# A change to a kernel

A Trainium2 kernel in Tile for eight cores. Each change is traced through the code before it is run; then its result is given, and at the end why.

## The inputs

From the reference program:

~~~python
D_MODEL = 1024
BATCH = 1
SEQ = 2048
DEPTH = 1
CHUNK = 64
D_MIX = D_MODEL
M_WIDTH = D_MIX // 2
M_HEADS = 4
M_HEAD_DIM = M_WIDTH // M_HEADS
M_CONV = 4
F_WIDTH = D_MIX // 4
F_HEADS = 4
F_HEAD_DIM = F_WIDTH // F_HEADS
Q_BLOCK = 128
C_WIDTH = D_MIX - M_WIDTH - F_WIDTH
C_GROUPS = 4
C_KERNEL = 31
RMS_EPS = 1e-6
LN_EPS = 1e-5
IN_WIDTHS = (M_WIDTH, M_WIDTH, M_WIDTH, M_WIDTH, M_WIDTH, M_HEADS, M_HEADS,
             F_WIDTH, F_WIDTH, F_WIDTH, F_WIDTH, F_HEADS,
             C_WIDTH, C_WIDTH, C_WIDTH)
D_IN = 5 * M_WIDTH + 2 * M_HEADS + 4 * F_WIDTH + F_HEADS + 3 * C_WIDTH
kernel_name = "hybrid_mlstm_fox_conformer_adaln"
_first_inputs = setup_float32
_narrow_inputs = setup_float32
~~~

## The kernel

This version passes the check below. Parts that the changes do not touch are left out, as marked.

~~~python
import math
from concourse import mybir
import concourse.bass as bass
AF = mybir.ActivationFunctionType
ALU = mybir.AluOpType
AX = mybir.AxisListType
BF = mybir.dt.bfloat16
F32 = mybir.dt.float32
NEG = -1.0e30
GROUPS = [list(range(8))]
def input_shard_spec():
    ax = ("core_a", "core_b", "hbm")
    return {"w_ada": (None, None, ax), "b_ada": (None, ax)}
def kernel(tc, ins, outs):
    nc = tc.nc
    V, S, P, T = nc.vector, nc.scalar, nc.gpsimd, nc.tensor
    pid = nc.partition_id()
    hf = pid % 2
    hd = pid // 2
    x, w_in, b_in = ins["x"][0], ins["w_in"][0], ins["b_in"]
    w_ada, b_ada = ins["w_ada"][0], ins["b_ada"]
    w_out = ins["w_out"][0]
# ... lines 23 to 25 left out
    ds = bass.ds
    from contextlib import ExitStack
    with ExitStack() as es:
# ... lines 29 to 31 left out
        dram = es.enter_context(tc.tile_pool(name="dr", bufs=1, space=bass.MemoryType.DRAM))
        def sb(shape, dt, name, **kw):
            return pool.tile(shape, dt, name=name, **kw)
        def psA(name, dt=F32, shape=None):
            return pA.tile(shape or ([128, 512] if dt == F32 else [128, 1024]), dt, name=name, tag="A")
        def psB(name, shape=None):
            return pB.tile(shape or [128, 2, 512], F32, name=name, tag="B")
        R1 = sb([19, 128], BF, "R1")
        nc.scalar.dma_start(out=R1[0:8, :], in_=ins["c"][0].rearrange("(k p) -> k p", p=128))
# ... lines 41 to 76 stand in the diff
        rowu = sb([1, 2304], BF, "rowu", tag="rB")
        nc.scalar.dma_start(out=rowt[:, 0:NB], in_=b_in[0:1, :])
        nc.scalar.dma_start(out=rowu[:, 0:256], in_=ins["c_dw_b"][0:1, :])
        nc.scalar.dma_start(out=rowu[:, 256:512], in_=ins["c_ln_g"][0:1, :])
        nc.scalar.dma_start(out=rowu[:, 512:768], in_=ins["c_ln_b"][0:1, :])
        nc.scalar.dma_start(out=rowu[:, 768:1280], in_=ins["m_hn_g"][0:1, :])
# ... lines 83 to 87 left out
        brow = sb([1, 515], BF, "brow")
        crow = sb([1, 10, 128], BF, "crow")
        mcbr = sb([1, 256], BF, "mcbr")
        cw = sb([4, 2, 128], BF, "cw")
        dw2 = sb([31, 2, 64], BF, "dw2")
        def pick(dst, c0, n, w, j, row=None):
            V.tensor_copy(dst.rearrange("p (j w) -> p j w", w=w),
# ... lines 95 to 101 stand in the diff
            pick(cf[:, 0:256], 0, 512, 128, 2)
            pick(cf[:, 256:384], 2568, 256, 64, 2)
            for d in range(2):
                V.tensor_copy(crow[:, 3:6, d * 64:d * 64 + 64],
                              rowt[:, 3596:4364].rearrange("p (j n) -> p j n", n=256)[:, :, ds(hd * 64, 64)])
                V.tensor_copy(crow[:, 6:9, d * 64:d * 64 + 64],
                              rowu[:, 0:768].rearrange("p (j n) -> p j n", n=256)[:, :, ds(hd * 64, 64)])
            pick(cf[:, 1152:1280], 768, 512, 128, 1, rowu)
            pick(mcbr[:], 1280, 512, 128, 2, rowu)
            V.tensor_copy(cw[:], mcwt[:].rearrange("p (j n) -> p j n", n=512)[:, :, ds(hd * 128, 128)])
            for d in range(2):
                V.tensor_copy(dw2[:, d, :], dwwt[:, ds(hd * 64, 64)])
        ident = sb([128, 128], BF, "ident")
        identF = sb([128, 128], F32, "identF")
        for t in (ident, identF):
            P.memset(t[:], 0.0)
            P.affine_select(out=t[:], in_=t[:], compare_op=ALU.not_equal, fill=1.0, base=0,
                            pattern=[[-1, 128]], channel_multiplier=1)
# ... lines 120 to 122 left out
        P.affine_select(out=triu[:], in_=onesF[:], compare_op=ALU.is_ge, fill=0.0, base=0,
                        pattern=[[1, 128]], channel_multiplier=-1)
        mq = sb([128, 128], BF, "mq")
        mk = sb([128, 128], BF, "mk")
        zer = sb([128, 128], BF, "zer")
        V.memset(zer[:], 0.0)
        P.affine_select(out=mq[:], in_=zer[:], compare_op=ALU.is_ge, fill=NEG, base=0,
                        pattern=[[-1, 128]], channel_multiplier=1)
        P.affine_select(out=mk[:], in_=zer[:], compare_op=ALU.is_ge, fill=NEG, base=0,
                        pattern=[[1, 128]], channel_multiplier=-1)
        onesr = sb([1, 512], BF, "onesr")
# ... lines 134 to 141 left out
        hsel = sb([128, 3], F32, "hsel")
# ... lines 143 to 146 left out
        hfc, nhf, hmc = hsel[:, 0:1], hsel[:, 1:2], hsel[:, 2:3]
        lnc = sb([128, 1], F32, "lnc")
# ... lines 149 to 153 left out
        def rsqrt(dst, src, eps, w, p=128):
            P.tensor_scalar(out=dst, in0=src, scalar1=eps, scalar2=None, op0=ALU.add)
            P.tensor_tensor(dst, dst, mhalf[0:p, :].to_broadcast([p, w]), ALU.pow)
# ... lines 157 to 163 left out
        V.scalar_tensor_tensor(out=cs[:], in0=cth[:], scalar=1.0, in1=C1[:, 0:8], op0=ALU.add, op1=ALU.mult)
# ... lines 165 to 170 left out
        V.scalar_tensor_tensor(out=modl[:], in0=mps[:, 0:3], scalar=0.5, in1=C1[:, 16:19], op0=ALU.mult, op1=ALU.add)
        modA = sb([128, 8, 3], F32, "modA")
        with tc.collective(replica_groups=GROUPS, shared_outs=[modA[:]], sems=1) as cc:
            (recv,) = cc.sems
            inc = cc.remote_dma_broadcast_einops(modA[:], modl[:], remote_sem=recv, repeat="R p f -> S p R f")
            cc.wait_inc(recv, inc, acquire=[modA[:]])
        modf = modA[:].rearrange("p r f -> p (r f)")
        scl = sb([128, 8], F32, "scl")
        V.scalar_tensor_tensor(out=scl[:], in0=modf[:, 8:16], scalar=1.0, in1=C1[:, 8:16], op0=ALU.add, op1=ALU.mult)
        sft = modf[:, 0:8]
        ss = sb([128, 9], F32, "ss")
        rr = sb([128, 9], F32, "rr")
        junk = sb([128, 1024], BF, "junk")
        junk2 = sb([128, 1024], BF, "junk2")
        xn = sb([128, 8, 1024], BF, "xn", tag="xn")
# ... lines 186 to 191 stand in the diff
            else:
                V.scalar_tensor_tensor(out=junk2[0:n, :], in0=src, scalar=1.0, in1=src, op0=ALU.mult, op1=ALU.mult,
                                       accum_out=ss[0:n, i:i + 1])
        def apply_r(i, src, dst, n):
            V.tensor_scalar(out=dst, in0=src, scalar1=rr[0:n, i:i + 1], scalar2=32.0, op0=ALU.mult, op1=ALU.mult)
        def tposes(b):
            for k2 in range(4):
                tp = psA("tp", BF)
                for kk in range(2):
                    k = 2 * k2 + kk
                    for j in range(4):
                        T.transpose(tp[:, kk * 512 + j * 128:kk * 512 + j * 128 + 128],
                                    xn[:, b * 4 + j, k * 128:(k + 1) * 128], ident[:])
                for kk in range(2):
                    k = 2 * k2 + kk
                    if kk == 0:
                        V.tensor_scalar(out=hT[:, k, b, :], in0=tp[:, kk * 512:kk * 512 + 512], scalar1=scl[:, k:k + 1],
                                        scalar2=sft[:, k:k + 1], op0=ALU.mult, op1=ALU.add)
# ... lines 210 to 216 stand in the diff
                    sumsq(i, xs[:, i, :], 128)
# ... lines 218 to 233 stand in the diff
            T.matmul(ps[:, i:i + 1], lhsT=crow[:, i, :], rhs=onesr[:, 0:1], start=True, stop=True)
        for j in range(2):
            T.matmul(ps[:, 10 + 4 * j:14 + 4 * j], lhsT=cw[:, j, :], rhs=ident[0:4, 0:4], start=True, stop=True)
        T.matmul(ps[:, 32:63], lhsT=dw2[:].rearrange("p a b -> p (a b)"), rhs=ident[0:31, 0:31], start=True, stop=True)
        C2 = sb([128, 64], F32, "C2")
        V.tensor_copy(C2[:, 0:18], ps[:, 0:18])
        V.tensor_copy(C2[:, 32:63], ps[:, 32:63])
        c2 = lambda i: C2[:, i:i + 1]
        hb = sb([128, 4], F32, "hb")
        V.tensor_scalar(out=hb[:, 0:3], in0=C2[:, 7:10], scalar1=0.5, scalar2=None, op0=ALU.mult)
        V.tensor_scalar(out=hb[:, 3:4], in0=C2[:, 5:6], scalar1=0.5, scalar2=None, op0=ALU.mult)
# ... lines 245 to 310 stand in the diff
        for d0, r, c0, n in ((0, 0, 0, 4), (4, 1, 0, 8), (12, 0, 4, 4)):
            V.tensor_copy(X3[:, :, d0:d0 + n], GP[:, r, c0:c0 + n, :].rearrange("p c g -> p g c"))
        XF = X3[:, 1:3, :].rearrange("p g c -> p (g c)")
# ... lines 314 to 316 left out
        V.scalar_tensor_tensor(out=ga[:], in0=XF, scalar=-1.0, in1=XF, op0=ALU.mult, op1=ALU.min)
        S.preload_act_table_set("natural_log_exp_and_others")
        S.activation(gb[:], ga[:], AF.Exp)
        S.activation(gb[:], gb[:], AF.Ln, bias=1.0)
        V.scalar_tensor_tensor(out=lf[:], in0=XF, scalar=0.0, in1=gb[:], op0=ALU.min, op1=ALU.subtract)
# ... lines 322 to 343 left out
        V.tensor_scalar(out=ckF[k_, :], in0=aps[32:48, 0:128], scalar1=-1.0, scalar2=None, op0=ALU.mult)
# ... lines 345 to 355 left out
        V.tensor_scalar(out=cmD[:], in0=identF[0:16, 0:16], scalar1=Lc[:, 127:128], scalar2=None, op0=ALU.mult)
# ... lines 357 to 362 left out
        V.tensor_reduce(out=Pc[:], in_=cmD[:], op=ALU.add, axis=AX.X)
        ng = sb([16, 128], F32, "ng")
        V.tensor_scalar(out=ng[:], in0=Lc[:], scalar1=Pc[:], scalar2=-1.0, op0=ALU.max, op1=ALU.mult)
        Sel = sb([16, 8], F32, "Sel")
# ... lines 367 to 370 left out
        LOC = sb([128, 4, 8], F32, "LOC")
        V.tensor_copy(LOC[:, :, 0:4], ARR[:, :, ds(hf * 4, 4)])
        V.tensor_copy(LOC[:, :, 4:8], ARR[:, :, ds(12 - hf * 4, 4)])
        aL, bL, GpL, GeL = (LOC[:, i, :] for i in range(4))
        ngB = psB("ngB")
# ... lines 376 to 382 left out
        V.tensor_scalar(out=EX[:, 0:8], in0=EX[:, 0:8], scalar1=80.0, scalar2=None, op0=ALU.min)
        V.tensor_tensor(EX[:, 8:16], aL, GeL, ALU.subtract)
        V.tensor_scalar(out=EX[:, 8:16], in0=EX[:, 8:16], scalar1=lnc[:], scalar2=None, op0=ALU.add)
        V.tensor_tensor(EX[:, 16:24], GpL, GeL, ALU.subtract)
        for b in range(2):
            V.tensor_scalar(out=EX[:, 24 + 4 * b:28 + 4 * b], in0=GpL[:, 4 * b:4 * b + 4], scalar1=GpL[:, 4 * b:4 * b + 1],
                            scalar2=-1.0, op0=ALU.subtract, op1=ALU.mult)
        V.tensor_scalar(out=EX[:, 32:35], in0=GB[:, 4:13:4], scalar1=GpL[:, 4:5], scalar2=0.0,
                        op0=ALU.subtract, op1=ALU.min)
        S.activation(EXo[:, 0:35], EX[:, 0:35], AF.Exp)
# ... lines 393 to 431 stand in the diff
        Ul = sb([128, 2, 129], BF, "Ul")
        for b in range(2):
            kt = psA("kt", BF)
            for j in range(4):
                T.transpose(kt[:, j * 128:j * 128 + 128], kS[:, b, j * 128:j * 128 + 128], ident[:])
# ... lines 437 to 439 left out
            wp = psB("wp")
# ... lines 441 to 443 left out
            S.copy(Wst[:, 4 * b:4 * b + 4, :].rearrange("p (a c) d -> p a (c d)", a=2), wp[:, :, 0:258])
            for j in range(1, 4):
                prev = Wst[:, 4 * b, :] if j == 1 else Cl[:, 4 * b + j, :]
                dst = Cl[:, 4 * b + j + 1, :] if j < 3 else Ul[:, b, :]
                V.scalar_tensor_tensor(out=dst, in0=prev, scalar=dec[:, 4 * b + j:4 * b + j + 1], in1=Wst[:, 4 * b + j, :],
                                       op0=ALU.mult, op1=ALU.add)
        Ua = sb([128, 8, 258], BF, "Ua", tag="rB")
        with tc.collective(replica_groups=GROUPS, shared_outs=[Ua[:]], sems=1) as cc:
            (recv,) = cc.sems
# ... lines 453 to 458 stand in the diff
                for b in range(2):
                    T.matmul(cp[b * 64:b * 64 + 64, 0:512], lhsT=Wc[:, k, i * 64:i * 64 + 64], rhs=hT[:, k, b, :],
                             start=(k == 0), stop=(k == 7))
            hp = None
            if halo:
                hp = psA("chp")
                for k in range(8):
                    for b in range(2):
                        T.matmul(hp[b * 64:b * 64 + 64, 0:32], lhsT=Wc[:, k, i * 64:i * 64 + 64],
# ... lines 468 to 474 left out
        V.tensor_scalar(out=sg[:], in0=sg[:], scalar1=1.0, scalar2=0.5, op0=ALU.add, op1=ALU.mult)
        ap_, ah = cproj(0, True)
        V.scalar_tensor_tensor(out=u[:, 32:544], in0=ap_[:], scalar=c2(3), in1=sg[:, 32:544], op0=ALU.add, op1=ALU.mult)
        V.scalar_tensor_tensor(out=u[:, 0:32], in0=ah[:, 0:32], scalar=c2(3), in1=sg[:, 0:32], op0=ALU.add, op1=ALU.mult)
        V.tensor_scalar(out=u[:, 0:32], in0=u[:, 0:32], scalar1=hmc, scalar2=None, op0=ALU.mult)
# ... lines 480 to 485 left out
        V.scalar_tensor_tensor(out=czs[:], in0=thz[:], scalar=1.0, in1=zb[:], op0=ALU.add, op1=ALU.mult)
# ... lines 487 to 500 left out
        S.preload_act_table_set("natural_log_exp_and_others")
        S.activation(rs[:], vp2[:], AF.Ln, bias=epsc[:])
        S.activation(rs[:], rs[:], AF.Exp, scale=-0.5)
        xv = sb([128, 512], F32, "xv", tag="raw1")
        V.tensor_tensor(xv[:], xc[:], rs[:], ALU.mult)
        th2 = sb([128, 512], BF, "th2")
        S.activation(th2[:], xv[:], AF.Tanh, bias=hb[:, 1:2], scale=hb[:, 0:1])
# ... lines 508 to 514 stand in the diff
                                   scalar=0.25, in1=czs[h_, :].rearrange("p (s t) -> p s t", s=8),
                                   op0=ALU.mult, op1=ALU.mult)
        UA, UB = Ua[:, ds(hd * 2, 1), :], Ua[:, ds(hd * 2 + 1, 1), :]
# ... lines 518 to 522 left out
        V.tensor_scalar(out=car[:, 0, :], in0=U[0], scalar1=hfc, scalar2=None, op0=ALU.mult)
        V.tensor_scalar(out=car[:, 1, :], in0=U[0], scalar1=cco[:, 0:1], scalar2=None, op0=ALU.mult)
        for i in range(1, 3):
            V.scalar_tensor_tensor(out=car[:, 1, :], in0=U[i], scalar=cco[:, i:i + 1], in1=car[:, 1, :],
                                   op0=ALU.mult, op1=ALU.add)
        Cb = sb([128, 8, 129], BF, "Cb")
        qs = sb([128, 2, 512], BF, "qs")
        Pm = sb([128, 8, 128], BF, "Pm")
        den = sb([128, 8, 1], F32, "den")
        ho = sb([128, 8, 128], F32, "ho", tag="t2")
# ... lines 533 to 543 stand in the diff
                    V.tensor_copy(Cb[:, c, :], car[:, b, :])
                else:
                    loc = Wst[:, c - 1, :] if j == 1 else Cl[:, c, :]
                    V.scalar_tensor_tensor(out=Cb[:, c, :], in0=car[:, b, :], scalar=kap[:, c:c + 1], in1=loc,
                                           op0=ALU.mult, op1=ALU.add)
            sp = psA("sp")
            for j in range(4):
                cc_ = slice(j * 128, j * 128 + 128)
                T.matmul(sp[:, cc_], lhsT=kS[:, b, cc_], rhs=qS[:, b, cc_], start=True, stop=True)
# ... lines 553 to 568 left out
            for j in range(4):
                c = 4 * b + j
                V.scalar_tensor_tensor(out=ho[:, c, :], in0=np_[:, j // 2, (j % 2) * 129:(j % 2) * 129 + 128],
                                       scalar=den[:, c, :], in1=tho[:, c, 0:128], op0=ALU.mult, op1=ALU.mult)
# ... lines 573 to 671 stand in the diff
                e = psB("ed")
                for jj in range(2):
                    j = 2 * j2 + jj
                    q0 = b * 512 + j * 128
                    n = 512 - j * 128
                    T.matmul(e[:, jj, 0:n], lhsT=Ko[:, q0:q0 + 128], rhs=Qa[:, q0:q0 + n], start=True, stop=False)
                    T.matmul(e[:, jj, 0:128], lhsT=ident[:], rhs=mk[:], start=False, stop=True)
                for jj in range(2):
                    j = 2 * j2 + jj
                    n = 512 - j * 128
                    S.activation(PT[:, t0 + j, j * 128:512], e[:, jj, 0:n], AF.Exp)
        def full(K, Q, c0, n, t0):
            for j2 in range(n // 2):
                e = psB("ef")
                for jj in range(2):
                    j = c0 + 2 * j2 + jj
# ... lines 688 to 702 stand in the diff
                                   in1=op[:, 0:260], op0=ALU.mult, op1=ALU.add)
            rl = sb([128, 4, 1], F32, "rl%d" % b)
            V.tensor_scalar(out=rl[:], in0=O[:, :, 64:65], scalar1=2.0, scalar2=None, op0=ALU.mult)
            V.reciprocal(rl[:], rl[:])
            yf = sb([128, 4, 64], BF, "yf%d" % b)
            for j in range(4):
                V.scalar_tensor_tensor(out=yf[:, j, :], in0=O[:, j, 0:64], scalar=rl[:, j, :], in1=fzs[:, 4 * b + j, :],
                                       op0=ALU.mult, op1=ALU.mult)
            yt = psA("yft", BF)
# ... lines 712 to 714 left out
        def stage(b):
            yr = sb([128, 2, 8, 64], BF, "yr%d" % b)
            with tc.collective(replica_groups=GROUPS, shared_outs=[yr[:]], sems=1) as cc:
                (recv,) = cc.sems
                inc = cc.remote_dma_broadcast_einops(yr[:], ysend[b][:], remote_sem=recv,
# ... lines 720 to 734 left out
            V.scalar_tensor_tensor(out=ol[:], in0=zf, scalar=zss[:, 1:2], in1=fg[:], op0=ALU.mult, op1=ALU.mult)
            oa = sb([128, 8, 1024], BF, "oa%d" % b, tag="xn")
            with tc.collective(replica_groups=GROUPS, shared_outs=[oa[:]], sems=1) as cc:
                (recv,) = cc.sems
                inc = cc.remote_dma_broadcast_einops(oa[:], ol[:], remote_sem=recv, repeat="R p f -> S p R f")
                cc.wait_inc(recv, inc, acquire=[oa[:]])
            for h in range(2):
# ... lines 742 to 753 stand in the diff
        O1 = psA("o1")
        for j in range(4):
            for c in range(8):
                T.matmul(O1[:, j * 65:j * 65 + 65], lhsT=PT[:, 8 + c, j * 128:j * 128 + 128], rhs=V4[:, c, :],
                         start=(c == 0), stop=False)
# ... lines 759 to 763 stand in the diff
~~~

## The check

Each version is built for the chip and then run in the instruction-level simulator with its race detector on. The run must end, and the outputs must be finite and agree with the reference within bounds. A version can fail by a data race, a semaphore race, a deadlock, NaN or inf, wrong values, a read of memory that it has not written, or a refusal by the build. The simulator fills memory that was never written with NaN and refuses most reads of bytes that still belong to an earlier tile. Tile gives a tile its slot at its first write; tiles of one tag take their slots in the order in which the code first writes them, while other ready work may be reordered; a deadlock over slots is found when the kernel is built.

## Change 1, to the kernel above

~~~diff
--- before.py
+++ after.py
@@ -41,36 +41,38 @@
         nc.scalar.dma_start(out=R1[8:16, :], in_=ins["norm_g"][0].rearrange("(k p) -> k p", p=128))
         nc.scalar.dma_start(out=R1[16:19, :], in_=b_ada[0].rearrange("(k p) -> k p", p=128))
         wada = sb([128, 8, 384], BF, "wada", tag="t1")
-        nc.sync.dma_start(out=wada[:], in_=w_ada.rearrange("(k p) n -> p k n", p=128))
         xs = sb([128, 8, 1024], BF, "xs", tag="xs")
         xh = sb([64, 1024], BF, "xh", tag="xh")
         off = [hf * 512, 1536 - hf * 512]
         hoff = [hf * 480, 1504 - hf * 512]
-        Wr = sb([128, 8, 512], BF, "Wr", tag="t2")
-        Wg3 = sb([128, 8, 3], BF, "Wg3")
+        Wr = sb([128, 8, 448], BF, "Wr", tag="t2")
+        Wfg = sb([128, 8, 67], BF, "Wfg")
         Wqk = sb([128, 8, 256], BF, "Wqk")
         Wfq = sb([128, 8, 128], BF, "Wfq")
         Wc = sb([128, 8, 192], BF, "Wc")
-        def ldx(b):
-            for j in range(2):
-                nc.sync.dma_start(
-                    out=xs[:, b * 4 + 2 * j:b * 4 + 2 * j + 2, :],
-                    in_=x[ds(off[b] + j * 256, 256), :].rearrange("(j p) f -> p j f", p=128))
+        def ldx(b, j):
+            nc.sync.dma_start(
+                out=xs[:, b * 4 + 2 * j:b * 4 + 2 * j + 2, :],
+                in_=x[ds(off[b] + j * 256, 256), :].rearrange("(j p) f -> p j f", p=128))
         def ldw(dst, c0, n, w, j):
             for i in range(j):
                 with nc.allow_non_contiguous_dma(reason="weight columns"):
                     nc.sync.dma_start(out=dst[:, :, i * w:(i + 1) * w],
                                       in_=w_in.rearrange("(k p) n -> p k n", p=128)[:, :, ds(hd * w + (c0 + i * n), w)])
-        ldx(0)
-        ldw(Wr[:, :, 0:384], 1024, 512, 128, 3)
-        ldw(Wr[:, :, 384:512], 3080, 256, 64, 2)
-        ldw(Wg3[:, :, 0:2], 2560, 4, 1, 2)
-        ldw(Wg3[:, :, 2:3], 3592, 4, 1, 1)
-        ldx(1)
+        ldx(0, 0)
+        nc.sync.dma_start(out=wada[:], in_=w_ada.rearrange("(k p) n -> p k n", p=128))
+        ldx(0, 1)
+        ldw(Wfq, 2568, 256, 64, 2)
+        ldw(Wfg[:, :, 0:64], 3080, 256, 64, 1)
+        ldw(Wfg[:, :, 64:66], 2560, 4, 1, 2)
+        ldw(Wfg[:, :, 66:67], 3592, 4, 1, 1)
+        ldx(1, 0)
+        ldx(1, 1)
         for bb in range(2):
             nc.sync.dma_start(out=xh[bb * 32:bb * 32 + 32, :], in_=x[ds(hoff[bb], 32), :])
-        ldw(Wfq, 2568, 256, 64, 2)
         ldw(Wqk, 0, 512, 128, 2)
+        ldw(Wr[:, :, 0:384], 1024, 512, 128, 3)
+        ldw(Wr[:, :, 384:448], 3336, 256, 64, 1)
         ldw(Wc, 3596, 256, 64, 3)
         NB = 4364
         rowt = sb([1, NB], BF, "rowt", tag="rA")
@@ -95,7 +97,8 @@
                           (rowt if row is None else row)[:, c0:c0 + n * j].rearrange("p (j n) -> p j n", n=n)[:, :, ds(hd * w, w)])
         def picks():
             pick(brow[:, 0:384], 1024, 512, 128, 3)
-            pick(brow[:, 384:512], 3080, 256, 64, 2)
+            pick(brow[:, 384:448], 3336, 256, 64, 1)
+            pick(brow[:, 448:512], 3080, 256, 64, 1)
             pick(brow[:, 512:514], 2560, 4, 1, 2)
             pick(brow[:, 514:515], 3592, 4, 1, 1)
             cf = crow[:].rearrange("p a b -> p (a b)")
@@ -186,6 +189,7 @@
         xnh = sb([64, 1024], BF, "xnh", tag="xnh")
         hT = sb([128, 8, 2, 512], BF, "hT", tag="hT")
         hTh = sb([128, 8, 64], BF, "hTh")
+        ysend = [sb([128, 8, 2, 64], BF, "ysend%d" % b) for b in range(2)]
         def sumsq(i, src, n):
             if i % 2 == 0:
                 S.activation(junk[0:n, :], src, AF.Square, accum_out=ss[0:n, i:i + 1])
@@ -210,7 +214,7 @@
                     else:
                         S.activation(hT[:, k, b, :], tp[:, kk * 512:kk * 512 + 512], AF.Identity,
                                      bias=sft[:, k:k + 1], scale=scl[:, k:k + 1])
-        for b in range(2):
+        def norm(b):
             for p2 in range(2):
                 i0 = 4 * b + 2 * p2
                 for i in (i0, i0 + 1):
@@ -218,16 +222,34 @@
                 rsqrt(rr[:, i0:i0 + 2], ss[:, i0:i0 + 2], 1024e-6, 2)
                 for i in (i0, i0 + 1):
                     apply_r(i, xs[:, i, :], xn[:, i, :], 128)
-            tposes(b)
-        sumsq(8, xh[:], 64)
-        rsqrt(rr[0:64, 8:9], ss[0:64, 8:9], 1024e-6, 1, 64)
-        apply_r(8, xh[:], xnh[:], 64)
-        tp = psA("tph", BF)
-        for k in range(8):
-            T.transpose(tp[:, k * 64:k * 64 + 64], xnh[:, k * 128:(k + 1) * 128], ident[0:64, 0:64])
-        for k in range(8):
-            V.tensor_scalar(out=hTh[:, k, :], in0=tp[:, k * 64:k * 64 + 64], scalar1=scl[:, k:k + 1],
-                            scalar2=sft[:, k:k + 1], op0=ALU.mult, op1=ALU.add)
+        KR = 68
+        Qa = sb([KR, 1024], BF, "Qa")
+        Ko = sb([KR, 1024], BF, "Ko")
+        K0 = sb([KR, 512], BF, "K0")
+        K4 = sb([KR, 1024], BF, "K4")
+        Qx = sb([KR, 512], BF, "Qx")
+        for t in (Qa, Ko, K0, K4):
+            P.memset(t[64:68, :], 1.0)
+        KVl = sb([128, 1024], BF, "KVl")
+        Gl = sb([128, 8, 3], F32, "Gl")
+        def foxproj(b):
+            fp = psA("fp")
+            for k in range(8):
+                T.matmul(fp[:], lhsT=Wfq[:, k, :], rhs=hT[:, k, b, :], start=(k == 0), stop=(k == 7))
+            gv = psA("gv")
+            for r in range(4):
+                o = gv[:, r * 67:r * 67 + 67]
+                for k in range(8):
+                    T.matmul(o, lhsT=hT[:, k, b, r * 128:r * 128 + 128], rhs=Wfg[:, k, :], start=(k == 0), stop=False)
+                T.matmul(o, lhsT=onesr[:, 0:128], rhs=brow[:, 448:515], start=False, stop=True)
+            gv3 = gv[:, 0:268].rearrange("p (r c) -> p r c", r=4)
+            V.tensor_copy(Gl[:, 4 * b:4 * b + 4, :], gv3[:, :, 64:67])
+            S.activation(KVl[b * 64:b * 64 + 64, 0:512], fp[64:128, :], AF.Identity, bias=C2[64:128, 2:3])
+            V.tensor_scalar(out=Qa[0:64, b * 512:(b + 1) * 512], in0=fp[0:64, :], scalar1=C2[0:64, 2:3], scalar2=0.125,
+                            op0=ALU.add, op1=ALU.mult)
+            S.copy(KVl[:, 512 + b * 256:768 + b * 256].rearrange("p (r c) -> p r c", r=4), gv3[:, :, 0:64])
+        norm(0)
+        tposes(0)
         picks()
         ps = psA("c2ps")
         for i in range(10):
@@ -245,66 +267,63 @@
         hb4 = sb([128, 1], F32, "hb4")
         V.tensor_scalar(out=hb4[:], in0=C2[:, 4:5], scalar1=0.5, scalar2=None, op0=ALU.mult)
         dqk = sb([128, 8, 128], BF, "dqk")
-        for j in range(8):
-            V.tensor_scalar(out=dqk[:, j, :], in0=ident[:], scalar1=c2(10 + j), scalar2=None, op0=ALU.mult)
+        V.tensor_tensor(dqk[:], ident[:].unsqueeze(1).to_broadcast([128, 8, 128]),
+                        C2[:, 10:18].unsqueeze(2).to_broadcast([128, 8, 128]), ALU.mult)
         dcv = sb([128, 31, 128], BF, "dcv", tag="rA")
-        for j in range(31):
-            V.tensor_scalar(out=dcv[:, j, :], in0=ident[:], scalar1=c2(32 + j), scalar2=None, op0=ALU.mult)
-        Vm = sb([128, 8, 129], BF, "Vm")
-        P.memset(Vm[:, :, 128:129], 1.0)
-        tho = sb([128, 8, 256], BF, "tho")
-        zs = sb([128, 8, 128], BF, "zs")
-        fzs = sb([128, 8, 64], BF, "fzs")
-        KVl = sb([128, 1024], BF, "KVl")
-        Gl = sb([128, 8, 3], F32, "Gl")
-        fzr = sb([128, 8, 64], BF, "fzr")
-        gpp = psA("gpp")
-        for rt in range(8):
-            b, c0 = rt // 4, (rt % 4) * 128
-            rp = psB("rp", [128, 512])
-            for k in range(8):
-                lt = hT[:, k, b, c0:c0 + 128]
-                T.matmul(rp[:], lhsT=lt, rhs=Wr[:, k, :], start=(k == 0), stop=False)
-                T.matmul(gpp[:, rt * 3:rt * 3 + 3], lhsT=lt, rhs=Wg3[:, k, :], start=(k == 0), stop=False)
-            T.matmul(rp[:], lhsT=onesr[:, 0:128], rhs=brow[:, 0:512], start=False, stop=True)
-            T.matmul(gpp[:, rt * 3:rt * 3 + 3], lhsT=onesr[:, 0:128], rhs=brow[:, 512:515], start=False, stop=True)
-            S.activation(tho[:, rt, :], rp[:, 128:384], AF.Tanh, scale=0.5)
-            V.tensor_copy(Vm[:, rt, 0:128], rp[:, 0:128])
-            S.copy(KVl[:, 512 + rt * 64:512 + rt * 64 + 64], rp[:, 384:448])
-            V.tensor_copy(fzr[:, rt, :], rp[:, 448:512])
-            V.scalar_tensor_tensor(out=zs[:, rt, :], in0=tho[:, rt, 128:256], scalar=1.0, in1=rp[:, 256:384],
-                                   op0=ALU.add, op1=ALU.mult)
-        V.tensor_copy(Gl[:].rearrange("p a b -> p (a b)"), gpp[:, 0:24])
-        fth = sb([128, 8, 64], BF, "fth")
-        S.activation(fth[:], fzr[:], AF.Tanh, scale=0.5)
-        V.scalar_tensor_tensor(out=fzs[:], in0=fth[:], scalar=1.0, in1=fzr[:], op0=ALU.add, op1=ALU.mult)
+        for j0, j1 in ((0, 8), (8, 16), (16, 24), (24, 31)):
+            P.tensor_tensor(dcv[:, j0:j1, :], ident[:].unsqueeze(1).to_broadcast([128, j1 - j0, 128]),
+                            C2[:, 32 + j0:32 + j1].unsqueeze(2).to_broadcast([128, j1 - j0, 128]), ALU.mult)
+        foxproj(0)
+        norm(1)
+        tposes(1)
+        foxproj(1)
         Gall = sb([128, 8, 24], F32, "Gall")
         with tc.collective(replica_groups=GROUPS, shared_outs=[Gall[:]], sems=1) as cc:
             (recv,) = cc.sems
             inc = cc.remote_dma_broadcast_einops(Gall[:], Gl[:].rearrange("p a b -> p (a b)"), remote_sem=recv,
                                                  repeat="R p f -> S p R f")
             cc.wait_inc(recv, inc, acquire=[Gall[:]])
-        KR = 69
-        Qa = sb([KR, 1024], BF, "Qa")
-        Ko = sb([KR, 1024], BF, "Ko")
-        K0 = sb([KR, 512], BF, "K0")
-        K4 = sb([KR, 1024], BF, "K4")
-        Qx = sb([KR, 512], BF, "Qx")
-        for t in (Qa, Ko, K0, K4):
-            P.memset(t[64:69, :], 1.0)
-        for b in range(2):
-            fp = psA("fp")
-            for k in range(8):
-                T.matmul(fp[:], lhsT=Wfq[:, k, :], rhs=hT[:, k, b, :], start=(k == 0), stop=(k == 7))
-            V.tensor_scalar(out=Qa[0:64, b * 512:(b + 1) * 512], in0=fp[0:64, :], scalar1=C2[0:64, 2:3], scalar2=0.125,
-                            op0=ALU.add, op1=ALU.mult)
-            S.activation(KVl[b * 64:b * 64 + 64, 0:512], fp[64:128, :], AF.Identity, bias=C2[64:128, 2:3])
-            V.tensor_copy(Ko[0:64, b * 512:(b + 1) * 512], KVl[b * 64:b * 64 + 64, 0:512])
         KVa = sb([128, 8, 1024], BF, "KVa", tag="xn")
         with tc.collective(replica_groups=GROUPS, shared_outs=[KVa[:]], sems=1) as cc:
             (recv,) = cc.sems
             inc = cc.remote_dma_broadcast_einops(KVa[:], KVl[:], remote_sem=recv, repeat="R p f -> S p R f")
             cc.wait_inc(recv, inc, acquire=[KVa[:]])
+        sumsq(8, xh[:], 64)
+        rsqrt(rr[0:64, 8:9], ss[0:64, 8:9], 1024e-6, 1, 64)
+        apply_r(8, xh[:], xnh[:], 64)
+        tp = psA("tph", BF)
+        for k in range(8):
+            T.transpose(tp[:, k * 64:k * 64 + 64], xnh[:, k * 128:(k + 1) * 128], ident[0:64, 0:64])
+        for k in range(8):
+            V.tensor_scalar(out=hTh[:, k, :], in0=tp[:, k * 64:k * 64 + 64], scalar1=scl[:, k:k + 1],
+                            scalar2=sft[:, k:k + 1], op0=ALU.mult, op1=ALU.add)
+        for b in range(2):
+            V.tensor_copy(Ko[0:64, b * 512:(b + 1) * 512], KVl[b * 64:b * 64 + 64, 0:512])
+        V.tensor_copy(Qx[0:67, :], Qa[0:67, ds(512 - hf * 512, 512)])
+        qk = []
+        for i in range(2):
+            raw = sb([128, 2, 544], BF, "raw%d" % i, tag="raw%d" % i)
+            hp = psA("hp")
+            for k in range(8):
+                T.matmul(hp[:, 0:64], lhsT=Wqk[:, k, i * 128:i * 128 + 128], rhs=hTh[:, k, :], start=(k == 0), stop=(k == 7))
+            V.tensor_scalar(out=raw[:, 0, 0:32], in0=hp[:, 0:32], scalar1=c2(i), scalar2=hfc, op0=ALU.add, op1=ALU.mult)
+            V.tensor_scalar(out=raw[:, 1, 0:32], in0=hp[:, 32:64], scalar1=c2(i), scalar2=None, op0=ALU.add)
+            for b in range(2):
+                qp = psA("qp")
+                for k in range(8):
+                    T.matmul(qp[:], lhsT=Wqk[:, k, i * 128:i * 128 + 128], rhs=hT[:, k, b, :], start=(k == 0), stop=(k == 7))
+                S.activation(raw[:, b, 32:544], qp[:], AF.Identity, bias=c2(i))
+            act = sb([128, 2, 512], BF, "act%d" % i)
+            for b in range(2):
+                cp = psA("cp")
+                for j in range(4):
+                    T.matmul(cp[:], lhsT=dqk[:, 4 * i + j, :], rhs=raw[:, b, 29 + j:541 + j], start=(j == 0), stop=False)
+                T.matmul(cp[:], lhsT=mcbr[:, i * 128:i * 128 + 128], rhs=onesr[:], start=False, stop=True)
+                th = sb([128, 512], BF, "th%d%d" % (i, b))
+                S.activation(th[:], cp[:], AF.Tanh, scale=0.5)
+                V.scalar_tensor_tensor(out=act[:, b, :], in0=th[:], scalar=1.0, in1=cp[:], op0=ALU.add, op1=ALU.mult)
+            qk.append(act)
+        qS, kS = qk
         GP = sb([128, 2, 8, 3], F32, "GP")
         V.tensor_copy(GP[:].rearrange("p r c g -> p r (c g)"), Gall[:, ds(hd * 2, 2), :])
         X3 = sb([128, 3, 16], F32, "X3")
@@ -393,39 +412,35 @@
         V.tensor_tensor(EXo[:, 34:35], EXo[:, 34:35], nhf, ALU.mult)
         em, ws, dec, kap, cco = EXo[:, 0:8], EXo[:, 8:16], EXo[:, 16:24], EXo[:, 24:32], EXo[:, 32:35]
         Dm = sb([128, 8, 128], BF, "Dm")
-        dar = sb([128, 8, 128], F32, "dar", tag="t3")
         Et = sb([128, 8, 128], BF, "Et")
+        aLc = sb([128, 8], F32, "aLc")
+        V.tensor_scalar(out=aLc[:], in0=aL, scalar1=lnc[:], scalar2=None, op0=ALU.add)
         for j in range(8):
             src = ngB[:, j // 4, (j % 4) * 128:(j % 4) * 128 + 128]
-            V.tensor_scalar(out=dar[:, j, :], in0=src, scalar1=aL[:, j:j + 1], scalar2=0.0, op0=ALU.add, op1=ALU.min)
             S.activation(Et[:, j, :], src, AF.Exp, bias=GpL[:, j:j + 1])
-        S.activation(Dm[:].rearrange("p a b -> p (a b)"), dar[:].rearrange("p a b -> p (a b)"), AF.Exp, bias=lnc[:])
-        P.affine_select(out=Dm[:], in_=Dm[:], compare_op=ALU.is_ge, fill=0.0, base=0,
-                        pattern=[[0, 8], [1, 128]], channel_multiplier=-1)
-        qk = []
-        for i in range(2):
-            raw = sb([128, 2, 544], BF, "raw%d" % i, tag="raw%d" % i)
-            hp = psA("hp")
-            for k in range(8):
-                T.matmul(hp[:, 0:64], lhsT=Wqk[:, k, i * 128:i * 128 + 128], rhs=hTh[:, k, :], start=(k == 0), stop=(k == 7))
-            V.tensor_scalar(out=raw[:, 0, 0:32], in0=hp[:, 0:32], scalar1=c2(i), scalar2=hfc, op0=ALU.add, op1=ALU.mult)
-            V.tensor_scalar(out=raw[:, 1, 0:32], in0=hp[:, 32:64], scalar1=c2(i), scalar2=None, op0=ALU.add)
-            for b in range(2):
-                qp = psA("qp")
+        for j in range(8):
+            src = ngB[:, j // 4, (j % 4) * 128:(j % 4) * 128 + 128]
+            T.matmul(src, lhsT=ident[:], rhs=mk[:], start=False, stop=True, skip_group_check=True)
+            S.activation(Dm[:, j, :], src, AF.Exp, bias=aLc[:, j:j + 1])
+        Vm = sb([128, 8, 129], BF, "Vm")
+        P.memset(Vm[:, :, 128:129], 1.0)
+        tho = sb([128, 8, 320], BF, "tho")
+        zz = sb([128, 8, 192], BF, "zz")
+        zs, fzs = zz[:, :, 0:128], zz[:, :, 128:192]
+        for r2 in range(4):
+            rp = psB("rp")
+            for rr_ in range(2):
+                rt = 2 * r2 + rr_
+                b, c0 = rt // 4, (rt % 4) * 128
                 for k in range(8):
-                    T.matmul(qp[:], lhsT=Wqk[:, k, i * 128:i * 128 + 128], rhs=hT[:, k, b, :], start=(k == 0), stop=(k == 7))
-                S.activation(raw[:, b, 32:544], qp[:], AF.Identity, bias=c2(i))
-            act = sb([128, 2, 512], BF, "act%d" % i)
-            for b in range(2):
-                cp = psA("cp")
-                for j in range(4):
-                    T.matmul(cp[:], lhsT=dqk[:, 4 * i + j, :], rhs=raw[:, b, 29 + j:541 + j], start=(j == 0), stop=False)
-                T.matmul(cp[:], lhsT=mcbr[:, i * 128:i * 128 + 128], rhs=onesr[:], start=False, stop=True)
-                th = sb([128, 512], BF, "th%d%d" % (i, b))
-                S.activation(th[:], cp[:], AF.Tanh, scale=0.5)
-                V.scalar_tensor_tensor(out=act[:, b, :], in0=th[:], scalar=1.0, in1=cp[:], op0=ALU.add, op1=ALU.mult)
-            qk.append(act)
-        qS, kS = qk
+                    T.matmul(rp[:, rr_, 0:448], lhsT=hT[:, k, b, c0:c0 + 128], rhs=Wr[:, k, :], start=(k == 0), stop=False)
+                T.matmul(rp[:, rr_, 0:448], lhsT=onesr[:, 0:128], rhs=brow[:, 0:448], start=False, stop=True)
+            sl = slice(2 * r2, 2 * r2 + 2)
+            S.activation(tho[:, sl, :], rp[:, :, 128:448], AF.Tanh, scale=0.5)
+            S.copy(Vm[:, sl, 0:128], rp[:, :, 0:128])
+            V.scalar_tensor_tensor(out=zz[:, sl, :], in0=tho[:, sl, 128:320], scalar=1.0, in1=rp[:, :, 256:448],
+                                   op0=ALU.add, op1=ALU.mult)
+        P.tensor_scalar(out=tho[:, :, 0:128], in0=tho[:, :, 0:128], scalar1=1.0, scalar2=None, op0=ALU.add)
         Kw = sb([128, 8, 128], BF, "Kw")
         Wst = sb([128, 8, 129], F32, "Wst")
         Cl = sb([128, 8, 129], F32, "Cl", tag="t1")
@@ -453,6 +468,82 @@
             inc = cc.remote_dma_broadcast_einops(Ua[:], Ul[:].rearrange("p a b -> p (a b)"), remote_sem=recv,
                                                  repeat="R p f -> S p R f")
             cc.wait_inc(recv, inc, acquire=[Ua[:]])
+        V0 = sb([128, 4, 65], BF, "V0")
+        V4 = sb([128, 8, 65], BF, "V4")
+        Vo = sb([128, 8, 65], BF, "Vo")
+        for t in (V0, V4, Vo):
+            P.memset(t[:, :, 64:65], 1.0)
+        flat = KVa[:].rearrange("p r f -> p (r f)")
+        V.tensor_copy(K0[0:64, :], flat[0:64, ds(hd * 2048, 512)])
+        V.tensor_copy(K4[0:64, 0:512], flat[0:64, ds(hd * 2048 + 1024 - hf * 1024, 512)])
+        V.tensor_scalar(out=K4[0:64, 512:1024], in0=flat[64:128, ds(hd * 2048 + 1024, 512)], scalar1=nhf[64:128, :],
+                        scalar2=None, op0=ALU.mult)
+        V.scalar_tensor_tensor(out=K4[0:64, 512:1024], in0=flat[0:64, ds(hd * 2048 + 1024, 512)], scalar=hfc[0:64, :],
+                               in1=K4[0:64, 512:1024], op0=ALU.mult, op1=ALU.add)
+        P.tensor_copy(Vo[:, :, 0:64], KVl[:, 512:1024].rearrange("p (c d) -> p c d", c=8))
+        V.tensor_copy(V0[:, :, 0:64], flat[:, ds(hd * 2048 + 512, 256)].rearrange("p (c d) -> p c d", c=4))
+        V.tensor_copy(V4[:, 0:4, 0:64], flat[:, ds(hd * 2048 + 1024 - hf * 1024 + 512, 256)].rearrange("p (c d) -> p c d", c=4))
+        V.tensor_copy(V4[:, 4:8, 0:64], flat[:, ds(hd * 2048 + 1792 - hf * 256, 256)].rearrange("p (c d) -> p c d", c=4))
+        mx = sb([128, 3, 4], F32, "mx")
+        mcol = sb([128, 2, 4], F32, "mcol")
+        mx2 = sb([128, 4, 2], F32, "mx2")
+        for i in range(4):
+            qi = slice(i * 128, i * 128 + 128)
+            n = (i + 1) * 128
+            mp1 = psA("mp1", BF)
+            T.matmul(mp1[:, 0:512], lhsT=Qx[0:67, qi], rhs=K0[0:67, :], start=True, stop=True)
+            T.matmul(mp1[:, 512:512 + n], lhsT=Qa[0:67, qi], rhs=Ko[0:67, 0:n], start=True, stop=False)
+            T.matmul(mp1[:, 512 + n - 128:512 + n], lhsT=ident[:], rhs=mq[:], start=False, stop=True)
+            V.reduce_max(mx[:, 0, i:i + 1], mp1[:, 0:512], axis=AX.X)
+            V.reduce_max(mx[:, 1, i:i + 1], mp1[:, 512:512 + n], axis=AX.X)
+        for i in range(4):
+            qi = slice(512 + i * 128, 512 + i * 128 + 128)
+            n = (i + 1) * 128
+            mp1 = psA("mp1", BF)
+            for j in range(2):
+                T.matmul(mp1[:, j * 512:j * 512 + 512], lhsT=Qa[0:67, qi], rhs=K4[0:67, j * 512:j * 512 + 512], start=True, stop=True)
+            mp2 = psA("mp2", BF)
+            T.matmul(mp2[:, 0:n], lhsT=Qa[0:67, qi], rhs=Ko[0:67, 512:512 + n], start=True, stop=False)
+            T.matmul(mp2[:, n - 128:n], lhsT=ident[:], rhs=mq[:], start=False, stop=True)
+            V.reduce_max(mx2[:, i, 0:1], mp1[:], axis=AX.X)
+            V.reduce_max(mx2[:, i, 1:2], mp2[:, 0:n], axis=AX.X)
+        V.tensor_reduce(out=mx[:, 2, :], in_=mx2[:], op=ALU.max, axis=AX.X)
+        hneg = sb([128, 2], F32, "hneg")
+        V.tensor_scalar(out=hneg[:], in0=hsel[:, 0:2], scalar1=1.0, scalar2=1e30, op0=ALU.subtract, op1=ALU.mult)
+        for b in range(2):
+            V.scalar_tensor_tensor(out=mcol[:, b, :], in0=mx[:, 0, :], scalar=hneg[:, b:b + 1], in1=mx[:, 1 + b, :],
+                                   op0=ALU.add, op1=ALU.max)
+        mh = sb([128, 8], BF, "mh")
+        V.tensor_scalar(out=mh[:], in0=mcol[:].rearrange("p a b -> p (a b)"), scalar1=-1.0, scalar2=None, op0=ALU.mult)
+        mt = psA("mt", BF)
+        T.transpose(mt[0:8, 0:128], mh[:], ident[:])
+        mts = sb([8, 128], BF, "mts")
+        V.tensor_copy(mts[:], mt[0:8, 0:128])
+        mdr = dram.tile([1, 1024], BF, name="mdr")
+        nc.sync.dma_start(out=mdr[:].rearrange("r (c t) -> (r c) t", t=128), in_=mts[:])
+        nc.sync.dma_start(out=Qa[67:68, :], in_=mdr[:])
+        nc.sync.dma_start(out=Qx[67:68, :], in_=mdr[:, ds(512 - hf * 512, 512)])
+        Wo = sb([128, 8, 1024], BF, "Wo", tag="xs")
+        V.tensor_copy(Wo[:, :, 0:1], KVa[:, :, 0:1])
+        nc.sync.dma_start(out=Wo[:, 0:8:2, :], in_=w_out[0:512, :].rearrange("(h p) n -> p h n", p=128))
+        nc.sync.dma_start(out=Wo[0:64, 1:8:2, :], in_=w_out[512:768, :].rearrange("(h p) n -> p h n", p=64))
+        nc.sync.dma_start(out=Wo[64:128, 1:8:2, :], in_=w_out[768:1024, :].rearrange("(h p) n -> p h n", p=64))
+        fg = sb([128, 1024], BF, "fg", tag="xh")
+        nc.sync.dma_start(out=fg[:], in_=ins["final_g"].rearrange("(o n) -> o n", o=1).to_broadcast([128, 1024]))
+        xr = sb([128, 2, 1024], BF, "xr")
+        base = ((0, 512), (1536, 1024))
+        for s in range(2):
+            for h in range(2):
+                nc.sync.dma_start(out=xr[h * 64:h * 64 + 64, s, :], in_=x[ds(pid * 64 + base[s][h], 64), :])
+        gdr = dram.tile([1, 1024], F32, name="gdr")
+        gB = sb([128, 1024], F32, "gB", tag="t3")
+        gcp = sb([128, 8], F32, "gcp")
+        V.tensor_copy(gcp[:], modf[:, 16:24])
+        with nc.allow_non_contiguous_dma(reason="gate columns to a row"):
+            nc.sync.dma_start(out=gdr[:].rearrange("o (k p) -> p (o k)", p=128), in_=gcp[:])
+        nc.sync.dma_start(out=gB[:], in_=gdr[:].to_broadcast([128, 1024]))
+        for k in range(8):
+            P.tensor_tensor(Wo[:, k, :], Wo[:, k, :], gB[:], ALU.mult)
         def cproj(i, halo):
             cp = psA("ccp")
             for k in range(8):
@@ -508,7 +599,6 @@
         sv = sb([128, 512], F32, "sv", tag="xnh")
         V.tensor_scalar(out=sv[:], in0=xv[:], scalar1=c2(7), scalar2=c2(8), op0=ALU.mult, op1=ALU.add)
         V.scalar_tensor_tensor(out=sv[:], in0=th2[:], scalar=1.0, in1=sv[:], op0=ALU.add, op1=ALU.mult)
-        ysend = [sb([128, 8, 2, 64], BF, "ysend%d" % b) for b in range(2)]
         for b in range(2):
             h_ = slice(b * 64, b * 64 + 64)
             V.scalar_tensor_tensor(out=ysend[b][64:128, :, 1, :], in0=sv[h_, :].rearrange("p (s t) -> p s t", s=8),
@@ -533,11 +623,11 @@
         st = sb([128, 8, 6], F32, "st")
         mv = sb([128, 8, 2], F32, "mv")
         rst = sb([128, 8], F32, "rst")
+        nmr = sb([128, 8], F32, "nmr")
         ym = sb([128, 8, 128], BF, "ym")
-        V.tensor_tensor(qs[:].rearrange("p a b -> p (a b)"), qS[:].rearrange("p a b -> p (a b)"),
+        P.tensor_tensor(qs[:].rearrange("p a b -> p (a b)"), qS[:].rearrange("p a b -> p (a b)"),
                         Et[:].rearrange("p a b -> p (a b)"), ALU.mult)
-        P.tensor_scalar(out=tho[:, :, 0:128], in0=tho[:, :, 0:128], scalar1=1.0, scalar2=None, op0=ALU.add)
-        for b in range(2):
+        def mlstm(b):
             for j in range(4):
                 c = 4 * b + j
                 if j == 0:
@@ -573,99 +663,17 @@
                 V.bn_stats(st[:, c, :], ho[:, c, :])
                 V.bn_aggr(mv[:, c, :], st[:, c, :])
             rsqrt(rst[:, 4 * b:4 * b + 4], mv[:, 4 * b:4 * b + 4, 1], 1e-5, 4)
+            V.scalar_tensor_tensor(out=nmr[:, 4 * b:4 * b + 4], in0=mv[:, 4 * b:4 * b + 4, 0], scalar=-1.0,
+                                   in1=rst[:, 4 * b:4 * b + 4], op0=ALU.mult, op1=ALU.mult)
             for j in range(4):
                 c = 4 * b + j
-                V.tensor_scalar(out=ho[:, c, :], in0=ho[:, c, :], scalar1=mv[:, c, 0:1], scalar2=rst[:, c:c + 1],
-                                op0=ALU.subtract, op1=ALU.mult)
+                S.activation(ho[:, c, :], ho[:, c, :], AF.Identity, bias=nmr[:, c:c + 1], scale=rst[:, c:c + 1])
             V.tensor_tensor(ym[:, 4 * b:4 * b + 4, :], ho[:, 4 * b:4 * b + 4, :], zs[:, 4 * b:4 * b + 4, :], ALU.mult)
             yt = psA("yt", BF)
             for j in range(4):
                 T.transpose(yt[:, j * 128:j * 128 + 128], ym[:, 4 * b + j, :], ident[:])
             S.activation(ysend[b][:, :, 0, :], yt[:, 0:512].rearrange("p (s t) -> p s t", s=8), AF.Identity,
                          scale=hb[:, 2:3])
-        V0 = sb([128, 4, 65], BF, "V0")
-        V4 = sb([128, 8, 65], BF, "V4")
-        Vo = sb([128, 8, 65], BF, "Vo")
-        for t in (V0, V4, Vo):
-            P.memset(t[:, :, 64:65], 1.0)
-        flat = KVa[:].rearrange("p r f -> p (r f)")
-        V.tensor_copy(K0[0:64, :], flat[0:64, ds(hd * 2048, 512)])
-        V.tensor_copy(K4[0:64, 0:512], flat[0:64, ds(hd * 2048 + 1024 - hf * 1024, 512)])
-        V.tensor_scalar(out=K4[0:64, 512:1024], in0=flat[64:128, ds(hd * 2048 + 1024, 512)], scalar1=nhf[64:128, :],
-                        scalar2=None, op0=ALU.mult)
-        V.scalar_tensor_tensor(out=K4[0:64, 512:1024], in0=flat[0:64, ds(hd * 2048 + 1024, 512)], scalar=hfc[0:64, :],
-                               in1=K4[0:64, 512:1024], op0=ALU.mult, op1=ALU.add)
-        P.tensor_copy(Vo[:, :, 0:64], KVl[:, 512:1024].rearrange("p (c d) -> p c d", c=8))
-        V.tensor_copy(V0[:, :, 0:64], flat[:, ds(hd * 2048 + 512, 256)].rearrange("p (c d) -> p c d", c=4))
-        V.tensor_copy(V4[:, 0:4, 0:64], flat[:, ds(hd * 2048 + 1024 - hf * 1024 + 512, 256)].rearrange("p (c d) -> p c d", c=4))
-        V.tensor_copy(V4[:, 4:8, 0:64], flat[:, ds(hd * 2048 + 1792 - hf * 256, 256)].rearrange("p (c d) -> p c d", c=4))
-        V.tensor_copy(Qx[0:67, :], Qa[0:67, ds(512 - hf * 512, 512)])
-        mx = sb([128, 3, 4], F32, "mx")
-        mcol = sb([128, 2, 4], F32, "mcol")
-        for i in range(4):
-            qi = slice(i * 128, i * 128 + 128)
-            n = (i + 1) * 128
-            mp1 = psB("mp1")
-            T.matmul(mp1[:, 0, :], lhsT=Qx[0:67, qi], rhs=K0[0:67, :], start=True, stop=True)
-            T.matmul(mp1[:, 1, 0:n], lhsT=Qa[0:67, qi], rhs=Ko[0:67, 0:n], start=True, stop=False)
-            T.matmul(mp1[:, 1, n - 128:n], lhsT=ident[:], rhs=mq[:], start=False, stop=True)
-            V.reduce_max(mx[:, 0, i:i + 1], mp1[:, 0, :], axis=AX.X)
-            V.reduce_max(mx[:, 1, i:i + 1], mp1[:, 1, 0:n], axis=AX.X)
-        mx2 = sb([128, 4, 2], F32, "mx2")
-        for i in range(4):
-            qi = slice(512 + i * 128, 512 + i * 128 + 128)
-            n = (i + 1) * 128
-            mp1 = psB("mp1")
-            for j in range(2):
-                T.matmul(mp1[:, j, :], lhsT=Qa[0:67, qi], rhs=K4[0:67, j * 512:j * 512 + 512], start=True, stop=True)
-            mp2 = psA("mp2")
-            T.matmul(mp2[:, 0:n], lhsT=Qa[0:67, qi], rhs=Ko[0:67, 512:512 + n], start=True, stop=False)
-            T.matmul(mp2[:, n - 128:n], lhsT=ident[:], rhs=mq[:], start=False, stop=True)
-            V.reduce_max(mx2[:, i, 0:1], mp1[:].rearrange("p a b -> p (a b)"), axis=AX.X)
-            V.reduce_max(mx2[:, i, 1:2], mp2[:, 0:n], axis=AX.X)
-        V.tensor_reduce(out=mx[:, 2, :], in_=mx2[:], op=ALU.max, axis=AX.X)
-        hneg = sb([128, 2], F32, "hneg")
-        V.tensor_scalar(out=hneg[:], in0=hsel[:, 0:2], scalar1=1.0, scalar2=1e30, op0=ALU.subtract, op1=ALU.mult)
-        for b in range(2):
-            V.scalar_tensor_tensor(out=mcol[:, b, :], in0=mx[:, 0, :], scalar=hneg[:, b:b + 1], in1=mx[:, 1 + b, :],
-                                   op0=ALU.add, op1=ALU.max)
-        mc = mcol[:].rearrange("p a b -> p (a b)")
-        mh = sb([128, 16], BF, "mh")
-        V.tensor_scalar(out=mh[:, 0:8], in0=mc, scalar1=-1.0, scalar2=None, op0=ALU.mult)
-        V.scalar_tensor_tensor(out=mh[:, 8:16], in0=mc, scalar=-1.0, in1=mh[:, 0:8], op0=ALU.mult, op1=ALU.subtract)
-        mt = psA("mt", BF)
-        T.transpose(mt[0:16, 0:128], mh[:], ident[:])
-        mts = sb([16, 128], BF, "mts")
-        V.tensor_copy(mts[:], mt[0:16, 0:128])
-        mdr = dram.tile([2, 1024], BF, name="mdr")
-        nc.sync.dma_start(out=mdr[:].rearrange("r (c t) -> (r c) t", t=128), in_=mts[:])
-        nc.sync.dma_start(out=Qa[67:69, :], in_=mdr[:])
-        nc.sync.dma_start(out=Qx[67:69, :], in_=mdr[:, ds(512 - hf * 512, 512)])
-        Wo = sb([128, 8, 1024], BF, "Wo", tag="xs")
-        nc.sync.dma_start(out=Wo[:, 0:8:2, :], in_=w_out[0:512, :].rearrange("(h p) n -> p h n", p=128))
-        nc.sync.dma_start(out=Wo[0:64, 1:8:2, :], in_=w_out[512:768, :].rearrange("(h p) n -> p h n", p=64))
-        nc.sync.dma_start(out=Wo[64:128, 1:8:2, :], in_=w_out[768:1024, :].rearrange("(h p) n -> p h n", p=64))
-        fg = sb([128, 1024], BF, "fg", tag="xh")
-        nc.sync.dma_start(out=fg[:], in_=ins["final_g"].rearrange("(o n) -> o n", o=1).to_broadcast([128, 1024]))
-        xr = sb([128, 2, 1024], BF, "xr")
-        base = ((0, 512), (1536, 1024))
-        for s in range(2):
-            for h in range(2):
-                nc.sync.dma_start(out=xr[h * 64:h * 64 + 64, s, :], in_=x[ds(pid * 64 + base[s][h], 64), :])
-        gt = psA("gt")
-        gcp = sb([128, 8], F32, "gcp")
-        V.tensor_copy(gcp[:], modf[:, 16:24])
-        T.matmul(gt[0:8, 0:128], lhsT=gcp[:], rhs=identF[:], start=True, stop=True)
-        gts = sb([8, 128], F32, "gts")
-        V.tensor_copy(gts[:], gt[0:8, 0:128])
-        gBp = psB("gBp")
-        for k in range(8):
-            T.matmul(gBp[:, k // 4, (k % 4) * 128:(k % 4) * 128 + 128], lhsT=identF[0:8, k:k + 1].to_broadcast([8, 128]),
-                     rhs=gts[:], start=True, stop=True)
-        gB = sb([128, 1024], F32, "gB", tag="t3")
-        S.copy(gB[:], gBp[:].rearrange("p a b -> p (a b)"))
-        for k in range(8):
-            P.tensor_tensor(Wo[:, k, :], Wo[:, k, :], gB[:], ALU.mult)
         PT = sb([128, 20, 512], BF, "PT", tag="hT")
         def diag(b, t0):
             for j2 in range(2):
@@ -688,15 +696,6 @@
                     T.matmul(e[:, jj, :], lhsT=K[:, j * 128:j * 128 + 128], rhs=Q, start=True, stop=True)
                 S.activation(PT[:, t0 + 2 * j2:t0 + 2 * j2 + 2, :].rearrange("p a b -> p (a b)"),
                              e[:].rearrange("p a b -> p (a b)"), AF.Exp)
-        full(K0, Qx[:], 0, 4, 0)
-        diag(0, 4)
-        OX = sb([128, 260], F32, "OX")
-        oxp = psA("oxp")
-        for j in range(4):
-            for c in range(4):
-                T.matmul(oxp[:, j * 65:j * 65 + 65], lhsT=PT[:, c, j * 128:j * 128 + 128], rhs=V0[:, c, :],
-                         start=(c == 0), stop=(c == 3))
-        V.tensor_copy(OX[:], oxp[:, 0:260])
         def finish(b, op):
             O = sb([128, 4, 65], F32, "O%d" % b)
             V.scalar_tensor_tensor(out=O[:].rearrange("p a b -> p (a b)"), in0=OX[:], scalar=hsel[:, b:b + 1],
@@ -742,12 +741,22 @@
                 nc.sync.dma_start(
                     out=out[base[b][h]:base[b][h] + 512, :].rearrange("(s p) n -> p s n", p=64),
                     in_=oa[h * 64:h * 64 + 64, :, :])
+        full(K0, Qx[:], 0, 4, 0)
+        diag(0, 4)
+        OX = sb([128, 260], F32, "OX")
+        oxp = psA("oxp")
+        for j in range(4):
+            for c in range(4):
+                T.matmul(oxp[:, j * 65:j * 65 + 65], lhsT=PT[:, c, j * 128:j * 128 + 128], rhs=V0[:, c, :],
+                         start=(c == 0), stop=(c == 3))
+        V.tensor_copy(OX[:], oxp[:, 0:260])
         O0 = psA("o0")
         for j in range(4):
             for c in range(j + 1):
                 T.matmul(O0[:, j * 65:j * 65 + 65], lhsT=PT[:, 4 + c, j * 128:j * 128 + 128], rhs=Vo[:, c, :],
                          start=(c == 0), stop=(c == j))
         finish(0, O0)
+        mlstm(0)
         stage(0)
         full(K4, Qa[:, 512:1024], 0, 8, 8)
         diag(1, 16)
@@ -759,5 +768,6 @@
             for c in range(j + 1):
                 T.matmul(O1[:, j * 65:j * 65 + 65], lhsT=PT[:, 16 + c, j * 128:j * 128 + 128], rhs=Vo[:, 4 + c, :],
                          start=False, stop=(c == j))
+        mlstm(1)
         finish(1, O1)
         stage(1)
~~~

### Trace

1. Hunks in order.
- Loads: `wada` moves behind `ldx(0, 0)`; `Wr` becomes 448 wide (tag t2); `Wfg` [128,8,67] replaces `Wg3`; DMA order changes.
- `picks`: `brow` 384:448 now comes from column 3336, 448:512 from 3080.
- `ysend` is allocated earlier.
- `norm(b)` and `foxproj(b)` are new; `KR` goes from 69 to 68.
- `dqk` and `dcv` become broadcast products, `dcv` on the Pool engine (tag rA).
- Halo, `Qx` copy and q/k convolution move before the gate arithmetic.
- `dar` goes; `Dm` gets its mask by matmul into `ngB`.
- The `rp` loop moves behind `Dm`, with `tho` 320 and `zz` 192 wide.
- The fox preparation moves before the convolution; `mp1` and `mp2` become bf16 tiles of tag A; `mdr` has one row; the gate row goes through DRAM `gdr`.
- `mlstm(b)` becomes a function with `nmr`; the tail is reordered.

2. Do the weight columns still match their biases? In `foxproj`, `Wfg` columns are 0:64 from 3080, 64:66 from 2560, 66 from 3592. `brow[:, 448:515]` holds 3080, then 512:514 from 2560, then 514 from 3592. They match. In `Wr`, 0:384 from 1024 and 384:448 from 3336 match `brow[:, 0:448]`.

3. `foxproj` accumulation: r=0 writes `gv` 0:67, r=3 writes 201:268, all in one bank. Each r runs k=0..7 and then its bias before the next `start=True`. Clearing the bank's bits at the next r cannot hurt a finished sum. `Gl` takes columns 64:67, `KVl` takes 0:64 at 512+b*256. `picks()`, `C2` and `onesr` all precede `foxproj(0)`. Both calls precede the two collectives that send `Gl` and `KVl`.

4. Tag changes. `dcv` follows `rowt` in rA, and the reads of `rowt` sit in `picks()`, before it. `KVa` follows `xn`, last read by `tposes(1)`. `Wo` follows `xs`, read in `norm(1)`. `fg` follows `xh`, read by the halo code above it. `PT` follows `hT`, whose last readers (`rp` loop, `cproj`) stand earlier in the code. `ho` follows `Wr`, last read in the `rp` loop. No later write is needed to release an earlier tile here.

5. `dcv` shapes: slices 0:8, 8:16, 16:24, 24:31 use `C2` 32:40 up to 56:63. `C2[:, 32:63]` was written from `ps`. All operands are SBUF, so the Pool engine may read them. `dqk` uses 10:18, inside the written 0:18.

6. Does the early `Qx` copy miss rows 64:67 of `Qa`? The printed writes of `Qa` are the memset of 64:68, rows 0:64 in `foxproj`, and row 67 by DMA. The first two precede `V.tensor_copy(Qx[0:67, :], ...)`. Row 67 of `Qx` comes from its own DMA. Lines 345 to 355 are left out; no printed line writes `Qa` 64:67 later.
With one correction row dropped, the shift is the bf16 row maximum in both `Qa` and `Qx`, so numerator and denominator carry the same shift.

7. The `Dm` mask: `T.matmul(src, lhsT=ident[:], rhs=mk[:], start=False, stop=True, skip_group_check=True)`. All eight `Et` activations read `ngB` in earlier lines. For j=0 the target is bank 0, columns 0:128; for j=3 columns 384:512; for j=7 the same columns in bank 1.
Does the matmul add? The Trainium skill's PSUM page says that a matmul with `first_mm` clears the written-bits of the whole 2 KiB bank, and that a later one without it overwrites where the bit is clear. If `ngB` was filled by four `start=True` matmuls per bank, only the last 128 columns keep their bits. Then j=0,1,2 and 4,5,6 would hold the mask alone and `Dm` would be wrong. The filling of `ngB` is in left-out lines 376 to 382, so this stays an open risk. If the bits are set, unmasked entries give `ng + aL + lnc`; for them the removed `min` only clipped rounding above zero.

8. The `rp` loop: r2=0 fills rows 0 and 1 in the two banks of one B tile; r2=3 fills 6 and 7. `tho` takes 128:448. `zz` combines `tho[128:320]` with `rp[256:448]`: z then fz. `zs` and `fzs` are its slices. The widths agree, and `P.tensor_scalar` on `tho` touches SBUF only.

9. The maxima. Previously `mp1 = psB("mp1")` was F32; now `mp1 = psA("mp1", BF)`. By `psA`, that is a bf16 [128, 1024] tile, 2048 bytes, one bank. Writers:
- `T.matmul(mp1[:, 0:512], lhsT=Qx[0:67, qi], rhs=K0[0:67, :], start=True, stop=True)`
- `T.matmul(mp1[:, 512:512 + n], ..., start=True, stop=False)`
- `T.matmul(mp1[:, 512 + n - 128:512 + n], lhsT=ident[:], rhs=mq[:], start=False, stop=True)`

For i=0, n=128 and the last two write 512:640; for i=3, n=512, 512:1024 and then 896:1024. The second loop writes 0:512 and 512:1024 by j, and bf16 `mp2[:, 0:n]`. All go through `T.matmul`, not `T.transpose`.

10. Is a bf16 output legal for these? The other printed bf16 A tiles with a visible writer (`tp`, `tph`, `kt`, `yt`, `mt`) receive transposes only; the F32 ones receive matmuls. The PSUM page of the Trainium skill gives TensorE's output on trn2 as fp32, except that transposes write the input dtype uncast. The new matmuls break that rule, and two groups per trip also accumulate in that dtype. No printed line makes them transposes or widens the view. This is an operand that the hardware rule forbids, present at every build.

11. Remaining places. `Wo[:, :, 0:1]` is copied from `KVa`, then the three DMAs cover all rows of even and odd slots. `gdr` is written as k*128+p from `gcp[p, k]` and read back as a row; Tile tracks the DRAM tile. `mdr` takes 8 x 128 from `mts`. `nmr` is -mean*rstd, so the Identity activation gives (ho-mean)*rstd. For b=0, `finish(0)` and `mlstm(0)` both precede `stage(0)`; for b=1, `mlstm(1)` and `finish(1)` precede `stage(1)`. `OX` exists before `finish(0, O0)`.

12. Weighing. The first-met fault is the bf16 matmul output of step 10, which needs no schedule and would be met at the build. Behind it stands the bank-wide clearing of bits under the `Dm` mask, which would give wrong values but rests on unseen lines. The forecast is a refusal by the build, with some doubt over how strictly the output dtype is enforced.

Verdict before the run: the build refuses it (chance of passing: 36 in 100).

### Result

The version was refused by the build.

~~~text
AssertionError: matmul output must be fp32 out.dtype=bfloat16
~~~

## Why change 1 failed

Another version passed the same check. Against the failing version:

~~~diff
--- before.py
+++ after.py
@@ -418,9 +418,11 @@
         for j in range(8):
             src = ngB[:, j // 4, (j % 4) * 128:(j % 4) * 128 + 128]
             S.activation(Et[:, j, :], src, AF.Exp, bias=GpL[:, j:j + 1])
+        ngM = psB("ngM")
         for j in range(8):
-            src = ngB[:, j // 4, (j % 4) * 128:(j % 4) * 128 + 128]
-            T.matmul(src, lhsT=ident[:], rhs=mk[:], start=False, stop=True, skip_group_check=True)
+            src = ngM[:, j // 4, (j % 4) * 128:(j % 4) * 128 + 128]
+            T.matmul(src, lhsT=Sel[:, j:j + 1].to_broadcast([16, 128]), rhs=ng[:], start=True, stop=False)
+            T.matmul(src, lhsT=ident[:], rhs=mk[:], start=False, stop=True)
             S.activation(Dm[:, j, :], src, AF.Exp, bias=aLc[:, j:j + 1])
         Vm = sb([128, 8, 129], BF, "Vm")
         P.memset(Vm[:, :, 128:129], 1.0)
@@ -490,7 +492,7 @@
         for i in range(4):
             qi = slice(i * 128, i * 128 + 128)
             n = (i + 1) * 128
-            mp1 = psA("mp1", BF)
+            mp1 = psB("mp1", [128, 1024])
             T.matmul(mp1[:, 0:512], lhsT=Qx[0:67, qi], rhs=K0[0:67, :], start=True, stop=True)
             T.matmul(mp1[:, 512:512 + n], lhsT=Qa[0:67, qi], rhs=Ko[0:67, 0:n], start=True, stop=False)
             T.matmul(mp1[:, 512 + n - 128:512 + n], lhsT=ident[:], rhs=mq[:], start=False, stop=True)
@@ -499,10 +501,10 @@
         for i in range(4):
             qi = slice(512 + i * 128, 512 + i * 128 + 128)
             n = (i + 1) * 128
-            mp1 = psA("mp1", BF)
+            mp1 = psB("mp1", [128, 1024])
             for j in range(2):
                 T.matmul(mp1[:, j * 512:j * 512 + 512], lhsT=Qa[0:67, qi], rhs=K4[0:67, j * 512:j * 512 + 512], start=True, stop=True)
-            mp2 = psA("mp2", BF)
+            mp2 = psA("mp2")
             T.matmul(mp2[:, 0:n], lhsT=Qa[0:67, qi], rhs=Ko[0:67, 512:512 + n], start=True, stop=False)
             T.matmul(mp2[:, n - 128:n], lhsT=ident[:], rhs=mq[:], start=False, stop=True)
             V.reduce_max(mx2[:, i, 0:1], mp1[:], axis=AX.X)
~~~

The message likely first meets `mp1`; it names no tile, only an output dtype of bfloat16. The change wrote `mp1 = psA("mp1", BF)` and `mp2 = psA("mp2", BF)`. By `psA`, `BF` gives a bf16 tile of 128 by 1024. The first write in code order is `T.matmul(mp1[:, 0:512], lhsT=Qx[0:67, qi], rhs=K0[0:67, :], start=True, stop=True)`, a matmul and not a transpose. The same holds for the other matmuls into `mp1` and `mp2`. The PSUM page of the Trainium skill states the rule: on trn2 TensorE output is fp32, and only transposes write the input dtype. The message states it as "matmul output must be fp32".

The unchanged kernel had `psB("mp1")` and `psA("mp2")`, both F32, and its bf16 PSUM tiles with a printed writer receive `T.transpose`.

The repair returns to `psB("mp1", [128, 1024])` and `psA("mp2")`, so the outputs are F32. An `mp1` tile is then 4096 bytes, two banks, and each matmul stays inside one half. That cures the fault and does not merely silence the check. The `ngM` hunk concerns another matter. The build ends with the assertion, so there is no program.

The trace in hindsight. Steps 9 and 10 decided it: the bf16 tile is followed to its matmuls and held against the fp32 rule.

Step 1 is loose on the halo: that code already stood before the gate arithmetic, and the change moves it later, behind the two collectives. Step 10 is false in one count. It says "two groups per trip also accumulate in that dtype". Each trip has one: the pair on `mp1[:, 512:512 + n]` in the first loop, the pair on `mp2[:, 0:n]` in the second.

Step 7's second fault rests on left-out lines. The passing version does not have it: `ngM` gets its own `start=True` matmul before each mask. Whether the old form gave wrong values is not run. Step 6 also leaned on left-out lines; the passing version keeps the early `Qx` copy and the single shift row. Step 12's doubt about strict enforcement of the output dtype is settled.

To carry over. When a change turns a PSUM tile to bf16 to fit it into one bank, list every instruction that writes it: on trn2 a transpose may, but a `T.matmul` must write fp32.
